# A change to a kernel

A Trainium2 kernel in Tile. Each change is traced through the code before it is run; then its result is given, and at the end why.

## The inputs

From the reference program:

~~~python
D_MODEL = 1024
BATCH = 1
SEQ = 512
DEPTH = 1
DEC_BATCH = 1
DEC_SEQ = 32
PAST_LEN = 128
CHUNK = 64
PLE_DIM = 256
M_HEADS = 4
M_INNER = 2 * D_MODEL
M_HD = M_INNER // M_HEADS
CONV_W = 4
H_EXPAND = 128
H_WIDTH = D_MODEL
H_HEADS = H_WIDTH // H_EXPAND
IN_SIZES = (M_INNER, M_INNER, M_INNER, M_HEADS, M_HEADS, H_WIDTH, H_WIDTH, H_WIDTH, H_WIDTH, D_MODEL, D_MODEL)
N_IN = 3 * M_INNER + 2 * M_HEADS + 4 * H_WIDTH + 2 * D_MODEL
EPS = 1e-6
kernel_name = 'mlstm_hgrn2_gated_stream_step'
_drawn_inputs = setup_inputs
def setup_inputs(seed: int = 0) -> dict:
    key = jax.random.key(seed)
    ks = jax.random.split(key, 32)
    nrm = lambda k, s, sc: jax.random.normal(k, s, jnp.float32) * sc
    return {
        'x_prompt': nrm(ks[0], (BATCH, SEQ, D_MODEL), 1.0),
        'x_sample': nrm(ks[1], (DEC_BATCH, DEC_SEQ, D_MODEL), 1.0),
        'state_conv': nrm(ks[2], (DEPTH, DEC_BATCH, CONV_W - 1, M_INNER), 1.0),
        'state_mlstm_C': nrm(ks[3], (DEPTH, DEC_BATCH, M_HEADS, M_HD, M_HD), 0.05),
        'state_mlstm_n': nrm(ks[4], (DEPTH, DEC_BATCH, M_HEADS, M_HD), 0.05),
        'state_mlstm_m': nrm(ks[5], (DEPTH, DEC_BATCH, M_HEADS), 1.0),
        'state_hgrn': nrm(ks[6], (DEPTH, DEC_BATCH, H_HEADS, H_EXPAND, H_EXPAND), 0.1),
        'p_prompt': nrm(ks[7], (DEPTH, BATCH, SEQ, PLE_DIM), 1.0),
        'p_sample': nrm(ks[8], (DEPTH, DEC_BATCH, DEC_SEQ, PLE_DIM), 1.0),
        'norm_g': 1.0 + nrm(ks[9], (DEPTH, D_MODEL), 0.1),
        'w_in': nrm(ks[10], (DEPTH, D_MODEL, N_IN), D_MODEL ** -0.5),
        'b_ig': nrm(ks[11], (DEPTH, M_HEADS), 0.1),
        'b_fg': jnp.linspace(3.0, 6.0, M_HEADS)[None, :] + nrm(ks[12], (DEPTH, M_HEADS), 0.1),
        'conv_w': nrm(ks[13], (DEPTH, CONV_W, M_INNER), CONV_W ** -0.5),
        'conv_b': nrm(ks[14], (DEPTH, M_INNER), 0.02),
        'w_qm': nrm(ks[15], (DEPTH, M_HEADS, M_HD, M_HD), M_HD ** -0.5),
        'w_km': nrm(ks[16], (DEPTH, M_HEADS, M_HD, M_HD), M_HD ** -0.5),
        'mnorm_g': 1.0 + nrm(ks[17], (DEPTH, M_INNER), 0.1),
        'm_skip': 1.0 + nrm(ks[18], (DEPTH, M_INNER), 0.1),
        'w_brm': nrm(ks[19], (DEPTH, M_INNER, D_MODEL), M_INNER ** -0.5),
        'hgrn_lb': nrm(ks[20], (DEPTH + 1, H_WIDTH), 0.1),
        'hnorm_g': 1.0 + nrm(ks[21], (DEPTH, H_WIDTH), 0.1),
        'w_brh': nrm(ks[22], (DEPTH, H_WIDTH, D_MODEL), H_WIDTH ** -0.5),
        'w_out': nrm(ks[23], (DEPTH, D_MODEL, D_MODEL), D_MODEL ** -0.5),
        'w_ple': nrm(ks[24], (DEPTH, PLE_DIM, D_MODEL), PLE_DIM ** -0.5),
        'w_pg': nrm(ks[25], (DEPTH, D_MODEL, D_MODEL), D_MODEL ** -0.5),
        'final_g': 1.0 + nrm(ks[26], (D_MODEL,), 0.1),
    }
def setup_inputs(seed=0):
    import zlib
    import numpy as np
    out = dict(_drawn_inputs(seed))
    spreads = {}
    factors = {'state_hgrn': 8.0, 'm_skip': 3.442}
    for name, (base, spread) in spreads.items():
        noise = np.random.default_rng([zlib.crc32(name.encode()), seed]).standard_normal(out[name].shape)
        drawn = base * np.exp(spread * noise) if base else spread * noise
        out[name] = __import__('jax').numpy.asarray(drawn.astype(out[name].dtype))
    for name, factor in factors.items():
        out[name] = (out[name] * factor).astype(out[name].dtype)
    return out
~~~

## The kernel

This version passes the check below. Parts that the changes do not touch are left out, as marked.

~~~python
from contextlib import ExitStack, nullcontext
import numpy as np
import concourse.bass as bass
import concourse.tile as tile
from concourse import mybir
from concourse._compat import with_exitstack
F32 = mybir.dt.float32
F32R = mybir.dt.float32r
I32 = mybir.dt.int32
U8 = mybir.dt.uint8
AF = mybir.ActivationFunctionType
ALU = mybir.AluOpType
P = 128
D = 1024
KD = D // P
NS = 32
NP = 512
T = NS + NP
TH = T // 2
MH = 4
HD = 512
KH = HD // P
HH = 8
NB = NP // P
VW = HD + 4
VH = VW // 2
EPS = 1e-6
NEG = -1e30
HB = NP // 2 + NS
LEVELS = (1, 2, 4, 8, 16, 32, 64)
# ... lines 31 to 36 stand in the diff
WP = 512
NRAW = 6
NSUM = 4
NPIECE = 6
AHEAD = 3
SCRATCH = 1024
RAWAHEAD = 3
STAGES = (2, 1)
WQ = 256
BRCONV = 2
# ... lines 47 to 55 left out
TAIL = (5, 4)
V_FG, V_CW, V_CB, V_MG, V_SK, V_LB, V_HG, V_CS, V_GV = 0, 8, 72, 88, 104, 120, 136, 144, 192
NV = 195
@with_exitstack
def hybrid_step(ctx: ExitStack, tc: tile.TileContext, a, o):
    nc = tc.nc
    V, S, G, PE = nc.vector, nc.scalar, nc.gpsimd, nc.tensor
    cp = ctx.enter_context(tc.tile_pool(name="cp", bufs=1))
    wp = ctx.enter_context(tc.tile_pool(name="wp", bufs=NPIECE))
# ... lines 65 to 71 stand in the diff
        return sp.tile([P, SLOT], dt, tag="s", name=name)
    def eslot(name, dt=F32):
        return sp.tile([P, SLOT], dt, tag="e", name=name, bufs=NEVAC)
    def epair(name, dt=F32):
        return sp.tile([P, 2, SLOT], dt, tag="ee", name=name, bufs=2)
    def small(name, shape, dt=F32, bufs=2, tag=None):
        return tp.tile(shape, dt, tag=tag or name, name=name, bufs=bufs)
    def two(ap):
        return ap.rearrange("p (a b) -> p a b", a=2)
    def phalves(name):
        return [pd.tile([P, 512], F32, tag="h", name=f"{name}{b}") for b in range(2)]
# ... lines 83 to 89 stand in the diff
        V.tensor_tensor(lo[:, :T], src, hi[:, :T].bitcast(F32), ALU.subtract)
        return hi, lo
    def pair_tile(name, ring):
        t = xp.tile([P, 2 * T], F32R, tag=f"x{ring}", name=name)
        return t[:, :T], t[:, T:]
    def psplit(src, name, ring):
        hi, lo = pair_tile(name, ring)
        S.copy(hi, src)
        V.tensor_tensor(lo, src, hi.bitcast(F32), ALU.subtract)
        return hi, lo
    def raw_piece(src, name):
        raw = wp.tile([P, WP], F32, tag="wr", name=name, bufs=NRAW)
        nc.sync.dma_start(raw[:, : src.shape[-1]], src)
        return raw
    made = {}
    def high_piece(raw, name):
        hi = wp.tile([P, WP], F32R, tag="wh", name=name + "h")
        S.copy(hi, raw)
# ... lines 108 to 112 left out
    def split_piece(raw, name, cols=WP, chunk=WP, eng=V):
        hi = wp.tile([P, WP], F32R, tag="wh", name=name + "h")
        lo = wp.tile([P, WP], F32R, tag="wl", name=name + "l")
        for c in range(0, cols, chunk):
            c = slice(c, min(c + chunk, cols))
            high = S.copy(hi[:, c], raw[:, c])
            low = eng.tensor_tensor(lo[:, c], raw[:, c], hi[:, c].bitcast(F32), ALU.subtract)
        made[name] = high, low
        return hi, lo
    def weight(src, name, cols=1024, eng=V, chunk=WP):
        raws = [(raw_piece(src[:, c : min(c + WP, cols)], f"{name}r{c}"), min(WP, cols - c)) for c in range(0, cols, WP)]
# ... lines 124 to 163 left out
    vec = cp.tile([P, NV], F32, name="vec")
    def pick(out, op, base, chan, step, keep, fill):
        G.memset(out, keep)
        G.affine_select(
            out=out, in_=out, compare_op=op, fill=fill, base=base, pattern=[[step, P]], channel_multiplier=chan
        )
# ... lines 170 to 184 left out
    ident = cp.tile([P, P], F32, name="ident")
    pick(ident, ALU.not_equal, 0, 1, -1, 0.0, 1.0)
    ones = cp.tile([P, 2], F32, name="ones")
    G.memset(ones, 1.0)
    zero4 = cp.tile([P, 4], F32, name="zero4")
    G.memset(zero4, 0.0)
    one4 = cp.tile([P, 4], F32, name="one4")
# ... lines 192 to 195 left out
    def rms_cols(acc, blocks, name, pc=None):
        pc = pc or paux(name + "pc")
# ... lines 198 to 200 left out
        for i, (t0, m) in enumerate(blocks):
            PE.matmul(pc[:m, 0, 2 * i : 2 * i + 2], acc[:, t0 : t0 + m], ones, start=True, stop=True)
        i = 0
        while i < n:
# ... lines 205 to 208 left out
            V.tensor_scalar(st[:m, i:j], pc[:m, 0, 2 * i : 2 * j : 2], 1.0 / D, EPS, ALU.mult, ALU.add)
# ... lines 210 to 213 left out
    def bcast(out, r, i, m):
        PE.matmul(out, r[:m, i : i + 1].to_broadcast([m, P]), ident[:m, :m], start=True, stop=True)
# ... lines 216 to 225 left out
    def conv_in(ft, acc, raw):
        ub = conv_tile(ft)
        for b, places in enumerate(conv_parts(ub)):
            for d, c in places:
                if raw:
                    V.tensor_tensor(d, acc[b][:, c], rb[:, b * TH + c.start : b * TH + c.stop], ALU.mult)
                else:
                    S.copy(d, acc[b][:, c])
# ... lines 234 to 251 left out
    uo = cp.tile([P, 16, 2, 3], F32, name="uo")
    ya_d = dr.tile([KD, P, T], F32, name="ya_d")
    ya = []
    st8 = [dict(ub=[], cc=[], cs=[], vt=[], z=[]) for _ in range(MH)]
    cmask = cp.tile([P, P], F32, name="cmask")
    pick(cmask, ALU.is_ge, 0, -1, 1, 0.0, NEG)
    anti = cp.tile([P, P], F32, name="anti")
    pick(anti, ALU.not_equal, 1 - P, 1, 1, 0.0, 1.0)
    cmask3 = cp.tile([3 * NS, NS], F32, name="cmask3")
    vone = cp.tile([3 * NS, 4], F32, name="vone")
# ... lines 262 to 272 stand in the diff
    one, other = half(0), half(1)
    def xf_sums(k):
        ring = f"x{int(k in (1, 2))}"
        h = xp.tile([P, 4, TH], F32R, tag=ring, name=f"xfh{k}")
        l = xp.tile([P, 4, TH], F32R, tag=ring, name=f"xfl{k}")
        u = cp.tile([P, T], F32, tag="lm", name=f"xu{k}")
        x11, x12 = u[:, one], u[:, other]
        x21, x22 = (tp.tile([P, TH], F32, tag="half", name=f"xv{k}{b}", bufs=3) for b in range(2))
        (h1, l1), (h2, l2) = ([t.bitcast(F32) for t in xs[i]] for i in (k, k + KD // 2))
# ... lines 282 to 288 left out
        S.copy(h[:, :2], two(u))
        V.tensor_tensor(l[:, :2], two(u), h[:, :2].bitcast(F32), ALU.subtract)
        S.copy(h[:, 2], x21)
# ... lines 292 to 296 left out
    class One:
        def __init__(self, key, unit, cut, then):
            self.key, self.unit, self.cut, self.then = key, unit, cut, then
            self.ps = None
# ... lines 301 to 319 left out
        def run(self, i):
            def go(pump=None):
                if i == 0:
                    self.ps = phalves(f"d{self.unit}")
                halves = (slice(0, self.cut), slice(self.cut, T))
                for k in (2 * i, 2 * i + 1):
                    xh, xl = xs[k]
                    for j, (x, xx) in enumerate(((0, xh), (0, xl), (1, xh))):
                        for b, c in enumerate(halves):
                            PE.matmul(
                                self.ps[b][:, : c.stop - c.start],
# ... lines 331 to 335 left out
                    if k == KD - 1:
                        self.then(self.ps)
                    yield
# ... lines 339 to 341 left out
    class Two:
# ... lines 343 to 360 left out
        def make(self, form):
            def go(raw):
                a, b = self.unit, self.other
                q = self.sums
                def add(name, x, y):
                    q[name] = wp.tile([P, WP], F32, tag="wu", name=f"w{name}{a}", bufs=NSUM)
# ... lines 367 to 377 left out
        def stages(self, form):
# ... lines 379 to 383 left out
            def add(name, x, y):
                q[name] = wp.tile([P, WP], F32, tag="wu", name=f"w{name}{a}", bufs=NSUM)
# ... lines 386 to 398 left out
            def low(raw):
                self.w[form].append(low_piece(source(raw), self.w[form][0], f"w{form}{a}"))
            return sums, high, low
# ... lines 402 to 408 left out
        def run(self, form, half, start, after):
            def go(pump=None):
                if form == "a11":
                    self.ps = phalves(f"d{self.unit}")
                    self.tiles = [d() for d in self.dests]
                ps = self.ps[half][:, :TH]
                wh, wl = self.w[form]
                for k in range(KD // 2):
                    xh, xl = self.moving(form, k)
                    c = slice(k * P, (k + 1) * P)
                    for j, (ww, xx) in enumerate(((wh, xh), (wh, xl), (wl, xh))):
                        end = k == KD // 2 - 1 and j == 2
                        PE.matmul(
                            ps, ww[:, c], xx, start=(start and k == 0 and j == 0), stop=end,
                            skip_group_check=not start,
                        )
                    if k == 1:
                        yield
                if pump is None or not pump.staged:
                    after(ps)
                else:
                    pump.late.append(lambda: after(ps))
                yield
            return go
        def keep(self, name, ps):
            t = tp.tile([P, TH], F32, tag="half", name=f"{name}{self.unit}", bufs=3)
            with tc.high_priority():
                S.copy(t, ps)
                self.t[name] = t
        def put(self, i, b, ps, t, how):
            with tc.high_priority():
                for d, c in self.tiles[i][1][b]:
                    if how == "add":
                        V.tensor_tensor(d, ps[:, c], t[:, c], ALU.add)
                    elif how == "minus":
                        V.scalar_tensor_tensor(d, ps[:, c], -1.0, t[:, c], ALU.mult, ALU.subtract)
                    else:
                        S.mul(d, ps[:, c], -1.0)
        def after1(self, ps):
            self.keep("t1", ps)
        def after6(self, ps):
            self.keep("t16", ps)
        def after7(self, ps):
            self.keep("t167", ps)
            if self.late is not None:
                self.put(1, 1, self.late, self.t["t167"], "minus")
        def after2(self, ps):
            self.put(0, 0, ps, self.t["t1"], "add")
        def after5(self, ps):
            if "t167" in self.t:
                self.put(1, 1, ps, self.t["t167"], "minus")
            else:
                self.late = ps
        def after4(self, ps):
            self.put(1, 0, ps, None, "flip")
            self.thens[1](self.tiles[1][0])
        def after3(self, ps):
            self.put(0, 1, ps, self.t["t16"], "add")
# ... lines 467 to 472 left out
    class Pump:
# ... lines 474 to 527 left out
        def prepare(self, upto):
            while self.made[0] < min(upto, len(self.order)):
                i = self.made[0]
                self.load(i)
                if self.makes[i]:
                    with tc.issue_after(self.behind.ins) if self.behind is not None else nullcontext():
                        self.makes[i](self.raw)
                self.made[0] += 1
        def steps(self):
            if self.staged:
# ... lines 538 to 540 left out
                for i, b in enumerate(self.order):
                    for _ in b[3](self):
                        if self.late:
                            self.pending = i + 2 + AHEAD
                        yield
                return
            for i, b in enumerate(self.order):
                self.prepare(i + 1 + AHEAD)
                yield from b[3](self)
        def defer(self, n, f):
            if self.staged:
                self.due.append((self.done + n, f))
            else:
                f()
# ... lines 555 to 632 left out
    def stage_gates(fg, ig):
# ... lines 634 to 636 left out
        ct = tp.tile([P, T + NS], F32, tag="bc", name="rst")
        rst = ct[:MH, :T]
        ct = tp.tile([P, T + NS], F32, tag="bc", name="d0")
        d0 = ct[:MH, :T]
        S.activation(fg, fg, AF.Identity, bias=gv[:, 1:2])
# ... lines 642 to 644 left out
        S.activation(e, e, AF.Ln, bias=1.0)
# ... lines 646 to 669 left out
        S.activation(em, em, AF.Exp, scale=-1.0)
# ... lines 671 to 688 left out
    def stage_cols(rr, wl, em, r3s):
        pc = paux("cols")
# ... lines 691 to 704 left out
    def stage_decay(h):
        bc = tp.tile([P, T + NS], F32, tag="bc", name=f"bc{h}")
        nc.sync.dma_start(bc, nm_d[h : h + 1, :].to_broadcast([P, T + NS]))
# ... lines 708 to 711 left out
        for j in range(NB):
            V.tensor_tensor(dj[j][:, :P], bc[:, NS + j * P : NS + (j + 1) * P], cmask, ALU.add)
        V.tensor_tensor(ds, bc[: 3 * NS, :NS], cmask3, ALU.add)
        for j in range(NB):
            for i in range(j, NB):
                d = dj[j][:, (i - j) * P : (i - j + 1) * P]
                src = d if i == j else bc[:, NS + i * P : NS + (i + 1) * P]
                S.activation(d, src, AF.Exp, bias=col[:, combo[(j, i)], h : h + 1])
        decayed = S.activation(ds, ds, AF.Exp, bias=cols[:, 0, h : h + 1])
        wi = cp.tile([P, NS], F32, name=f"wi{h}")
        G.tensor_copy(wi, bc[:, T : T + NS])
        st8[h].update(dj=dj, ds=ds, wi=wi, decayed=decayed)
    def triple(src, name, after=None):
        t = small(name, [P, KH, 3, NS], bufs=1)
        for f in range(KH):
            with tc.issue_after(after.ins) if after is not None else nullcontext():
                last = G.tensor_copy(t[:, f], src[f][:, :NS].rearrange("p (o t) -> p o t", o=1).to_broadcast([P, 3, NS]))
        return t.rearrange("p f o t -> p f (o t)"), last
    def stage_k(h):
        cs = st8[h]["cs"]
        kf, ks = [], []
        for u in range(2):
            w = st8[h].pop("wk", None) or weight(a["w_km"][h, u], f"wk{h}{u}", eng=V if h else G)
            for f in range(2):
# ... lines 736 to 748 left out
                S.copy(kh[:, :NP], t[:, NS:T])
                V.tensor_tensor(kl[:, :NP], t[:, NS:T], kh[:, :NP].bitcast(F32), ALU.subtract)
                ks.append((kh, kl))
        ksm, copied = triple(kf, "ksm")
        st8[h].update(kf=kf, ks=ks, ksm=ksm, copied=copied)
        return first
    def stage_q(h, u):
        t = st8[h]
        if u == 0:
            t.update(qs=[], qf=small("qf", [P, KH * NS]), qw=small("qw", [P, KH, 2, NS], F32R))
        w = t.pop("wq", None) or weight(a["w_qm"][h, u], f"wq{h}{u}")
        for f in range(2):
# ... lines 761 to 769 left out
            S.copy(t["qf"][:, i * NS : (i + 1) * NS], acc[0][:, :NS])
            for b in range(2):
                with tc.high_priority():
                    read = S.copy(qh[:, half(b)], acc[b])
                    low = V.tensor_tensor(ql[:, half(b)], acc[b], qh[:, half(b)].bitcast(F32), ALU.subtract)
            t["qs"].append((qh, ql))
        if u:
            with tc.issue_after(read.ins):
                S.activation(small("silu", [1, 2]), ident[:1, :2], AF.Silu)
        return low
    def stage_scores(h):
        dj, ds, wi, ks, ksm, qs, qf, qw = (st8[h][k] for k in ("dj", "ds", "wi", "ks", "ksm", "qs", "qf", "qw"))
        for i in range(KH):
            qt = small("qt", [P, NS])
            G.tensor_tensor(qt, qf[:, i * NS : (i + 1) * NS], wi, ALU.mult)
            G.tensor_copy(qw[:, i, 0], qt)
            G.tensor_tensor(qw[:, i, 1], qt, qw[:, i, 0].bitcast(F32), ALU.subtract)
        sh2, sl2 = slot(f"sh2{h}", F32R), slot(f"sl2{h}", F32R)
        st = []
        for j in range(NB):
            pn = paux(f"sc{h}{j}")
            n = NP - j * P
            for f in range(KH):
                for i, (x, y) in enumerate(((0, 0), (0, 1), (1, 0))):
                    PE.matmul(
                        pn[:, 0, :n],
# ... lines 796 to 800 left out
            with tc.high_priority():
                V.tensor_tensor(dj[j], pn[:, 0, :n], dj[j], ALU.mult)
# ... lines 803 to 806 left out
            with tc.high_priority():
                S.copy(sh, dj[j])
                low = V.tensor_tensor(sl, dj[j], sh.bitcast(F32), ALU.subtract)
            st.append((sh, sl))
        pn = paux(f"scs{h}")
        for f in range(KH):
            PE.matmul(
                pn[: 3 * NS, 0, :NS],
                ksm[:, f],
# ... lines 816 to 819 left out
        dss = small("dss", [3 * NS, NS], F32R)
        V.tensor_tensor(ds, pn[: 3 * NS, 0, :NS], ds, ALU.mult)
        V.tensor_copy(dss, ds)
        V.tensor_tensor(dss[2 * NS :], ds[2 * NS :], dss[2 * NS :].bitcast(F32), ALU.subtract)
        st8[h].update(st=st, dss=dss)
        return low
    def memory(h, f, kw, vv, pool=paux):
        pn = pool(f"C{h}{f}")
        pn = pn if isinstance(pn, list) else [pn[:, 0], pn[:, 1]]
        for b in range(NB):
            for j, (x, y) in enumerate(((0, 0), (0, 1), (1, 0))):
                for g in range(2):
                    PE.matmul(
                        pn[g][:, :VH],
# ... lines 834 to 838 left out
            if b < NB - 1:
                yield
        co = eslot(f"Co{h}{f}")
        with tc.high_priority():
            for g in range(2):
                S.copy(co[:, g * VH : (g + 1) * VH], pn[g][:, :VH])
        nc.sync.dma_start(o["Cp"][h, f], co[:, :VW])
        yield
    kv_d = dr.tile([2 * NB, 2, P, VW], F32, name="kv_d")
    def mchain(h, pump):
        t = st8[h]
        kf, ksm, wi = t["kf"], t["ksm"], t["wi"]
        kw = []
        for b in range(NB):
            yield 4 if h else 1
            pt = paux(f"kt{h}{b}")
            for f in range(KH):
                PE.transpose(pt[:, 0, f * P : (f + 1) * P], kf[f][:, NS + b * P : NS + (b + 1) * P], ident)
            kh, kl = slot(f"kwh{h}{b}", F32R), slot(f"kwl{h}{b}", F32R)
            wc = col[:, 10 + b, h : h + 1]
            with tc.high_priority():
                S.mul(kh[:, :HD], pt[:, 0, :], wc)
                V.scalar_tensor_tensor(kl[:, :HD], pt[:, 0, :], wc, kh[:, :HD].bitcast(F32), ALU.mult, ALU.subtract)
            kw.append((kh, kl))
        yield 4 if h else 1
        pt = paux(f"kts{h}")
        for f in range(KH):
            PE.transpose(pt[: 3 * NS, 0, f * P : (f + 1) * P], ksm[:, f], ident)
        kws = small("kws", [3 * NS, HD], F32R, bufs=1)
        wc = cols[:, 1, h : h + 1]
        with tc.high_priority():
            S.mul(kws, pt[: 3 * NS, 0, :], wc)
            lo = slice(2 * NS, 3 * NS)
            V.scalar_tensor_tensor(kws[lo], pt[lo, 0, :], wc[lo], kws[lo].bitcast(F32), ALU.mult, ALU.subtract)
# ... lines 873 to 875 left out
        def old(f):
# ... lines 877 to 881 left out
            with tc.high_priority():
                S.copy(ch[:, :VW], c0[f][:, :VW])
                V.tensor_tensor(cl[:, :VW], c0[f][:, :VW], ch[:, :VW].bitcast(F32), ALU.subtract)
            return ch, cl
        if h:
            yield max(0, max(pump.when["v", f] for f in range(KH)) - pump.done)
        vt = t["vt"]
        vv = []
        for b in range(NB):
            yield 1
            pt = paux(f"vt{h}{b}")
            for f in range(KH):
                PE.transpose(pt[:, 0, f * P : (f + 1) * P], vt[f][:, NS + b * P : NS + (b + 1) * P], ident)
            vh, vl = slot(f"vh{h}{b}", F32R), slot(f"vl{h}{b}", F32R)
            with tc.high_priority():
                S.copy(vh[:, :HD], pt[:, 0, :])
                V.tensor_tensor(vl[:, :HD], pt[:, 0, :], vh[:, :HD].bitcast(F32), ALU.subtract)
# ... lines 899 to 901 left out
        yield 1
        pt = paux(f"vts{h}")
        vsm, copied = triple(vt, "vsm", t["copied"])
        for f in range(KH):
            PE.transpose(pt[: 3 * NS, 0, f * P : (f + 1) * P], vsm[:, f], ident)
        vs = small("vs", [3 * NS, VW], F32R, bufs=1)
        with tc.high_priority():
            S.copy(vs[:, :HD], pt[: 3 * NS, 0, :])
        G.tensor_copy(vs[:, HD:VW], vone)
        lo = slice(NS, 2 * NS)
        with tc.high_priority():
            low = V.tensor_tensor(vs[lo, :HD], pt[lo, 0, :], vs[lo, :HD].bitcast(F32), ALU.subtract)
        if h == 0:
            with tc.issue_after(low.ins):
                for k in (1, 2):
                    xf[k] = xf_sums(k)
        yield 4
        olds = [old(0), old(1)]
        def new_memory(f, g):
            pn = pd.tile([P, 512], F32, tag="h", name=f"Cs{h}{f}{g}")
            v = slice(g * VH, (g + 1) * VH)
            PE.matmul(pn[:, :VH], kws[:, f * P : (f + 1) * P], vs[:, v], start=True, stop=True)
            with tc.high_priority():
                V.scalar_tensor_tensor(c0[f][:, v], c0[f][:, v], wi[:, NS - 1 : NS], pn[:, :VH], ALU.mult, ALU.add)
# ... lines 926 to 938 left out
        st, dss, qw = (t[k] for k in ("st", "dss", "qw"))
# ... lines 940 to 954 left out
        def sample():
            pn = paux(f"nm{h}{NB}")
            for f in range(KH):
                ch, cl = olds[f]
                last = f == KH - 1
                for g in range(2):
                    v = slice(g * VH, (g + 1) * VH)
                    if last:
                        PE.matmul(pn[:NS, g, :VH], dss, vs[:, v], start=False, stop=False)
                    for x, m in ((1, 1), (0, 2)) if last else ((0, 2), (1, 1)):
                        PE.matmul(
                            pn[: m * NS, g, :VH],
                            qw[:, f, :m].rearrange("p o t -> p (o t)"),
# ... lines 968 to 973 left out
            with tc.high_priority():
                S.copy(two(ysm[:NS, :VW]), pn[:NS, :, :VH])
                yl = slot(f"yl{h}")
                S.copy(two(yl[:NS, :VW]), pn[NS : 2 * NS, :, :VH])
# ... lines 978 to 980 left out
        for i in range(NB):
            if i == NB - 1:
                ysm = sample()
            pn = paux(f"nm{h}{i}")
            for j in range(i + 1):
                for q, (x, y) in enumerate(((0, 0), (0, 1), (1, 0))):
                    for g in range(2):
                        PE.matmul(
                            pn[:, g, :VH],
# ... lines 990 to 997 left out
            with tc.high_priority():
                S.copy(two(y[:, :VW]), pn[:, :, :VH])
# ... lines 1000 to 1003 left out
        with tc.high_priority():
# ... lines 1005 to 1022 left out
        hs = []
        for f in range(KH):
            yield max(GAP if f == 0 else 1, pump.when["z", f] - pump.done)
            ft = h * KH + f
            pt = paux(f"yt{ft}")
            for b in range(NB):
                PE.transpose(pt[:, 0, b * P : (b + 1) * P], yb[b][:, f * P : (f + 1) * P], ident)
            PE.transpose(pt[:, 1, :P], yb[NB][:, f * P : (f + 1) * P], ident)
# ... lines 1031 to 1034 left out
            V.scalar_tensor_tensor(c[:, NS:T], pt[:, 0, :], g, c[:, NS:T], ALU.mult, ALU.add)
            V.scalar_tensor_tensor(c[:, :NS], pt[:, 1, :NS], g, c[:, :NS], ALU.mult, ALU.add)
            V.tensor_tensor(c[:, :T], c[:, :T], z[:, :T], ALU.mult)
            hs.append(split(c[:, :T], f"hm{ft}"))
        t["hs"] = hs
    def stage_br(h):
        hs = st8[h]["hs"]
        for u in range(4):
            w = weight(a["w_brm"][h, u], f"wbm{h}{u}")
            for f in range(2):
# ... lines 1045 to 1047 left out
                acc = dense(w, f * P, 256, P, hs, f"ya{h}{u}{f}")
                for b in range(2):
                    if h == 0:
                        S.copy(y[:, half(b)], acc[b])
# ... lines 1052 to 1058 left out
    lb, lc = cp.tile([P, HH], F32, name="lb"), cp.tile([P, HH], F32, name="lc")
# ... lines 1060 to 1063 left out
        V.tensor_tensor(le[:, 0, :], l0, lm, ALU.subtract)
        V.tensor_tensor(le[:, 1, :], l1, lm, ALU.subtract)
        with tc.issue_after(decayed.ins):
            S.activation(le, le, AF.Exp)
        def rest():
            V.tensor_tensor(lm, le[:, 0, :], le[:, 1, :], ALU.add)
            V.reciprocal(lm, lm)
            V.tensor_tensor(lb, le[:, 0, :], lm, ALU.mult)
            V.tensor_tensor(lc, le[:, 1, :], lm, ALU.mult)
        return rest
# ... lines 1074 to 1088 stand in the diff
                lmask[:, i, : 2 * P].rearrange("p (b t) -> p b t", b=2),
                sxt.rearrange("p (o t) -> p o t", o=1).to_broadcast([P, 2, P]),
                float(c),
                None,
# ... lines 1093 to 1098 stand in the diff
        V.memset(warm, 0.0)
        wps = paux("warm")
        for _ in range(WARM):
            PE.matmul(wps[:, 0, :P], warm, warm, start=True, stop=True)
        acc = [phalves("u0"), phalves("u1")]
        pc = paux("r0pc")
        u2 = paux("u2")
        acc.append([u2[:, 0], u2[:, 1]])
        def products(k):
# ... lines 1108 to 1138 left out
        r = rms_cols(sq[0][:, :T], [(0, NS)] + [(NS + b * P, P) for b in range(NB)], "r0", pc)
# ... lines 1140 to 1143 left out
        pb = paux("r0pb")
        for b in range(NB):
            bcast(pb[:, 0, b * P : (b + 1) * P], r, b + 1, P)
        bcast(pb[:, 1, 0:NS], r, 0, NS)
        steps(acc[3], w3, range(U3AT, KD))
        rb = slot("rb")
        S.copy(rb[:, NS:T], pb[:, 0, :])
        S.copy(rb[:, :NS], pb[:, 1, :NS])
        conv_scale(uin[0])
        def norm(k):
            t = xt[k]
            V.scalar_tensor_tensor(t[:, :T], t[:, :T], t[:, T : T + 1], rb[:, :T], ALU.mult, ALU.mult)
            xh = cp.tile([P, T], F32R, name=f"xh{k}")
            xl = cp.tile([P, T], F32R, name=f"xl{k}")
            S.copy(xh, t[:, :T])
# ... lines 1159 to 1172 left out
        for k in range(3, KD):
            norm(k)
            norm_low(k - 1)
            if k == 5:
                for b in range(2):
                    S.copy(fg[:, half(b)], gp[b][0:4, :TH])
                    S.copy(ig[:, half(b)], gp[b][32:36, :TH])
# ... lines 1180 to 1186 left out
        vt, cc, cs, pv = [], [], [], []
        cv = [conv_first(f, uin[f]) for f in range(KH)]
        def values():
            f = len(pv)
            pv.append(dense(wv[f], 0, P, P, xs if f else x0, f"v{f}"))
            if f + 2 < KH:
                wv.append(weight(a["w_in"][18 + f], f"wv{f + 2}", eng=G, chunk=WSPLIT))
        def values_out():
            t = eslot(f"vt{len(vt)}")
            for b in range(2):
                if vt:
                    S.copy(t[:, half(b)], pv[len(vt)][b])
                else:
                    V.tensor_tensor(t[:, half(b)], pv[0][b], rb[:, half(b)], ALU.mult)
            vt.append(t)
        def silu():
# ... lines 1203 to 1205 left out
            S.copy(hi[:, :T], cc[f][:, :T])
# ... lines 1207 to 1227 left out
    NA = NP // 2
    def unrev(t):
        return t[:, HB - 1 :: -1]
    def view(t, off, dims, n=T):
        base = t[:, 0:n]
        return bass.AP(base.tensor, base.offset + off, [list(base.ap[0])] + [list(d) for d in dims])
    chunks = ((slice(P, 2 * P), 1, 0), (slice(0, P), 0, 0), (slice(HB, HB + P), 0, 1), (slice(HB + P, T), 1, 1))
    csmp, wide = slice(NA, HB), slice(NA, NA + P)
    hs = [dict() for _ in range(HH)]
    gbs, yas = [None] * KD, [None] * KD
    def units():
        def forget(h, t):
            lbc, lcc = lb[:, h : h + 1], lc[:, h : h + 1]
            kq = epair(f"hkq{h}")
            kk = kq[:, 0]
            S.activation(kk[:, :T], t[:, :T], AF.Sigmoid, scale=-1.0)
            pump.defer(1, lambda: S.activation(t[:, :T], t[:, :T], AF.Sigmoid))
            pump.defer(2, lambda: S.mul(kk[:, :T], kk[:, :T], lcc))
            pump.defer(3, lambda: S.activation(t[:, :T], t[:, :T], AF.Identity, scale=lcc, bias=lbc))
            hs[h].update(tf=t, kk=kk, kq=kq)
        def query(h, t):
            qq = hs[h]["kq"][:, 1]
            S.activation(t[:, :T], t[:, :T], AF.Silu)
            hs[h].update(q0=t, qq=qq)
            tf = hs[h]["tf"]
            pump.defer(2, lambda: V.tensor_tensor(qq[:, :T], t[:, :T], tf[:, :T], ALU.mult))
        def turned(t):
            return t, (
                ((t[:, HB - 1 : HB - 1 - TH : -1], slice(0, TH)),),
                ((t[:, HB - 1 - TH :: -1], slice(0, HB - TH)), (t[:, HB:T], slice(HB - TH, TH))),
            )
        def value(h, t):
            hs[h]["ii"] = t
        def gate(h, t):
            S.activation(t[:, :T], t[:, :T], AF.Silu)
            hs[h]["gg"] = t
        def merge_a(f, t):
# ... lines 1265 to 1267 left out
            pump.defer(2, lambda: V.tensor_tensor(y, y, t[:, :T], ALU.mult))
# ... lines 1269 to 1272 left out
        for h in range(HH):
            yield Two(
# ... lines 1275 to 1279 left out
            yield Two(
# ... lines 1281 to 1285 left out
        for f in range(0, KD, 2):
            yield pair("ga", f, 80 + f, lambda f: plain(eslot(f"ga{f}")), merge_a)
            yield pair("gb", f, 88 + f, lambda f: plain(eslot(f"gb{f}")), merge_b)
    hgrn = units()
    with tc.manual_schedule(engines={mybir.EngineType.PE}):
        for h in range(MH):
            if h:
                stage_decay(h)
            else:
                values_out()
                st8[0].update(vt=vt, cc=cc, cs=cs)
                pump = Pump(fill(0))
                pump.to(EARLY)
# ... lines 1299 to 1308 left out
            low = stage_q(h, 1)
            if h == 0:
                pump.behind = low
            else:
                pump = Pump(fill(h))
                pump.to(2)
            low = stage_scores(h)
            if h == 0:
                with tc.issue_after(low.ins):
                    for k in (0, 3):
                        xf[k] = xf_sums(k)
                    lower_bounds()
            pump.run(mchain(h, pump))
            pump.end()
            if h < MH - 1:
                last = stage_br(h)
            if h == 0:
# ... lines 1326 to 1337 stand in the diff
        def keys(c):
            km = tp.tile([P, NA], F32, tag="vs", name=f"km{h}{c}", bufs=1)
            S.copy(
                km.rearrange("p (n j c) -> p n j c", j=2, c=c),
                view(kk, HB, ((2 * c, NA // (2 * c)), (c - HB, 2), (1, c))),
            )
            return km
        for li, c in enumerate(LEVELS):
            smp = c < NS
            n = HB if smp else NA
# ... lines 1348 to 1380 stand in the diff
            old = told.shape[-1]
            sides = ((0, nb, 1, 0, 0), (HB, na, 0, old - 2 * na, nb))
            for lo, m, first, to, _ in sides:
                x = view(kq.rearrange("p x t -> p (x t)"), lo + first * c, ((SLOT + (c if first == 0 else -c), 2), (2 * c, m), (1, c)))
                t = view(told, to + 1 - first, ((1 if first else -1, 2), (2, m), (0, c)), old)
                V.tensor_tensor(x, x, t, ALU.mult)
            if li + 1 < len(LEVELS):
                km = keys(LEVELS[li + 1])
            if old == 2 * (nb + na):
                t = told.rearrange("p (n t) -> p n t", t=2)
                V.tensor_tensor(tn, t[:, :, 0], t[:, :, 1], ALU.mult)
            else:
                for _, m, _, to, o_ in sides:
# ... lines 1394 to 1415 stand in the diff
    def advance(h, at):
        for o, k in PIECES:
            if k == at and 0 <= h - 1 - o < HH:
                next(rest[h - 1 - o], None)
# ... lines 1420 to 1475 stand in the diff
                S.activation(osq, ov[:, b * P : (b + 1) * P], AF.Square, accum_out=hv[:, b : b + 1])
            else:
                S.activation(osq[:NS], osb[:NS], AF.Square, accum_out=hv[:NS, NB : NB + 1])
        def scale(b):
            if b < NB:
                S.mul(ov[:, b * P : (b + 1) * P], ov[:, b * P : (b + 1) * P], hr[:, b : b + 1])
            else:
                S.mul(osb[:NS], osb[:NS], hr[:NS, NB : NB + 1])
        pump.small[1] += [lambda b=b: square(b) for b in range(NB + 1)]
        yield 1
        while pump.small[1]:
            pump.trickle(1)
        pump.small[0] += [lambda: V.tensor_scalar(hv, hv, 1.0 / P, EPS, ALU.mult, ALU.add)] + rsqrt_steps(hr, hv, P, 5)
        yield 1
        while pump.small[0]:
            pump.trickle(0)
        pump.small[1] += [lambda b=b: scale(b) for b in range(NB + 1)]
        hs[h].update(ov=ov, osb=osb)
        yield 1
        while pump.small[1]:
            pump.trickle(1)
# ... lines 1497 to 1510 stand in the diff
    with tc.manual_schedule(engines={mybir.EngineType.PE}):
        pump = Pump(list(hgrn), staged=True)
        stage_br(MH - 1)
    with tc.manual_schedule(engines={mybir.EngineType.Activation, mybir.EngineType.DVE, mybir.EngineType.PE}):
        for h in range(HH):
            pump.to(pump.when["q", h] + START if h else LEAD)
            pump.run(chain(h))
        for h in (HH, HH + 1):
            for at in range(2 * len(LEVELS)):
# ... lines 1520 to 1525 stand in the diff
        nc.sync.dma_start(t[:, :T], a["pT"][k])
        ps_.append(split(t[:, :T], f"ps{k}"))
    def ple_units(n):
        for f in range(len(ple), len(ple) + n):
            w = weight(a["w_ple"][f], f"wple{f}", cols=2 * P)
            acc = dense(w, 0, P, P, ps_, f"ple{f}")
            t = slot(f"pleo{f}")
            for b in range(2):
                S.copy(t[:, half(b)], acc[b])
# ... lines 1535 to 1538 left out
    for f in range(KD):
# ... lines 1540 to 1546 left out
        S.copy(yh, t[:, :T])
# ... lines 1548 to 1562 left out
    def pg_unit(b, f):
        c = slice(b * TH, (b + 1) * TH)
        w = weight(a["w_pg"][f], f"wp{b}{f}")
        ps = pd.tile([P, 512], F32, tag="h", name=f"pg{b}{f}")[:, :TH]
        for k, (xh, xl) in enumerate(h1s):
            for j, (x, xx) in enumerate(((0, xh), (0, xl), (1, xh))):
                PE.matmul(
                    ps, part(w, k * P, P, x), xx[:, c], start=(k == 0 and j == 0), stop=(k == KD - 1 and j == 2)
                )
        t = eslot(f"pg{b}{f}")
        S.activation(t[:, :TH], ps, AF.Sigmoid)
# ... lines 1574 to 1580 left out
    def norm_bcast(b, r):
        pb = paux(f"r1pb{b}")
        for i, (t0, m) in enumerate(blocks):
            bcast(pb[:, 0, t0 : t0 + m], r, i, m)
        return pb
    def norm_out(b, pb):
        c = slice(b * TH, (b + 1) * TH)
        for f in range(KD):
            t = h1[f][:, c]
            V.scalar_tensor_tensor(t, t, vcol(V_FG + f), pb[:, 0, :TH], ALU.mult, ALU.mult)
            nc.sync.dma_start(o["y"][f, :, c], t)
    def memories():
        for f in range(KH):
            yield from memory(MH - 1, f, kw, vv, phalves)
# ... lines 1595 to 1628 left out
def kernel(**inputs):
# ... lines 1630 to 1640 left out
    gv[:MH] = np.stack([x["b_ig"][0], x["b_fg"][0], x["state_mlstm_m"][0, 0]], axis=1)
# ... lines 1642 to 1651 left out
    arrays = {
        "sxt": (np.arange(P)[:, None] ^ np.arange(P)[None, :]).astype(np.float32),
# ... lines 1654 to 1659 left out
        "w_qm": np.stack([_units(x["w_qm"][0, h], 256) for h in range(MH)]),
        "w_km": np.stack([_units(x["w_km"][0, h], 256) for h in range(MH)]),
        "w_brm": np.stack([_units(x["w_brm"][0, h * HD : (h + 1) * HD], 256) for h in range(MH)]),
# ... lines 1663 to 1699 left out
~~~

## The check

Each version is built for the chip and then run in the instruction-level simulator with its race detector on. The run must end, and the outputs must be finite and agree with the reference within bounds. A version can fail by a data race, a semaphore race, a deadlock, NaN or inf, wrong values, a read of memory that it has not written, or a refusal by the build. The simulator fills memory that was never written with NaN and refuses most reads of bytes that still belong to an earlier tile. Tile gives a tile its slot at its first write; tiles of one tag take their slots in the order in which the code first writes them, while other ready work may be reordered; a deadlock over slots is found when the kernel is built. The race detector takes semaphore waits and drains, with what follows from them, as order. Queue order serves between TensorE's matmuls and transposes, except in the row-tile case below; on another engine it does not order a compute instruction's write after an earlier compute instruction's read, whatever the distance. It also counts as data races, when nothing orders them, two engines on one PSUM bank and 32-partition quadrant, reads included; two matmuls from different row tiles of one tiling mode into one bank and quadrant; and two Pool instructions in which different Q7 cores both read or both write the same 16 partitions, the cores being counted from each operand's start partition. A wait on an engine's compute instruction covers its earlier compute instructions. Most reads of SBUF or PSUM bytes last written under another tensor's name are refused, padding included.

## Change 1, to the kernel above

~~~diff
--- before.py
+++ after.py
@@ -31,6 +31,7 @@
 GAP = 20
 STEPS = (4, 4, 4, 4, 4, 4, 4)
 START = 2
+APART = 2
 SLOT = 550
 NSLOT = 26
 NEVAC = 8
@@ -65,7 +66,16 @@
     xp = ctx.enter_context(tc.tile_pool(name="xp", bufs=KD // 2))
     sp = ctx.enter_context(tc.tile_pool(name="sp", bufs=NSLOT))
     tp = ctx.enter_context(tc.tile_pool(name="tp", bufs=2))
-    pa = ctx.enter_context(tc.tile_pool(name="pa", bufs=2, space=bass.MemoryType.PSUM))
+    psum = {}
+    def aux_pool(name, bufs):
+        if psum:
+            psum["stack"].close()
+        psum["stack"] = ExitStack()
+        psum["a"] = psum["stack"].enter_context(
+            tc.tile_pool(name=name, bufs=bufs, space=bass.MemoryType.PSUM, side="right", reuse_waits="tile")
+        )
+    aux_pool("pa", 2)
+    ctx.callback(lambda: psum["stack"].close())
     dr = ctx.enter_context(tc.tile_pool(name="dr", bufs=1, space=bass.MemoryType.DRAM))
     pd = ctx.enter_context(tc.tile_pool(name="pd", bufs=4, space=bass.MemoryType.PSUM))
     def slot(name, dt=F32):
@@ -83,7 +93,9 @@
     def half(b):
         return slice(b * TH, (b + 1) * TH)
     def paux(name):
-        return pa.tile([P, 2, 512], F32, tag="a", name=name)
+        return psum["a"].tile([P, 2, 512], F32, tag="a", name=name)
+    def pone(name):
+        return psum["a"].tile([P, 512], F32, tag="b", name=name)
     def split(src, name):
         hi, lo = slot(name + "h", F32R), slot(name + "l", F32R)
         S.copy(hi[:, :T], src)
@@ -262,11 +274,13 @@
     for i in range(3):
         G.tensor_copy(cmask3[i * NS : (i + 1) * NS], cmask[:NS, :NS])
         G.tensor_copy(vone[i * NS : (i + 1) * NS], (one4, zero4, one4)[i][:NS])
-    tri = cp.tile([P, 2, P], F32, name="tri")
-    pick(tri[:, 0, :], ALU.is_ge, 0, 1, -1, 1.0, 0.0)
-    pick(tri[:, 1, :], ALU.is_gt, 0, -1, 1, 1.0, 0.0)
+    low = cp.tile([P, HB], F32, name="low")
+    for b in range(2):
+        pick(low[:, b * P : (b + 1) * P], ALU.is_ge, 0, 1, -1, 1.0, 0.0)
+    G.memset(low[:, 2 * P :], 0.0)
+    G.tensor_copy(low[:NS, 2 * P :], low[:NS, :NS])
     sxt = cp.tile([P, P], F32, name="sxt")
-    dmask = cp.tile([P, HB], U8, name="dmask")
+    up = cp.tile([P, 2 * P], U8, name="up")
     def masks():
         t = cp.tile([P, T], F32, tag="lm", name="lmask")
         return t[:, :T].bitcast(U8)[:, : len(LEVELS) * HB].rearrange("p (l t) -> p l t", l=len(LEVELS))
@@ -1074,15 +1088,6 @@
     def level_masks():
         lmask = masks()
         nc.sync.dma_start(sxt, a["sxt"])
-        G.memset(dmask, 0.0)
-        V.tensor_scalar(
-            dmask[:, : 2 * P].rearrange("p (b t) -> p b t", b=2),
-            sxt.rearrange("p (o t) -> p o t", o=1).to_broadcast([P, 2, P]),
-            0.0,
-            None,
-            ALU.is_equal,
-        )
-        V.tensor_scalar(dmask[:NS, 2 * P :], sxt[:NS, :NS], 0.0, None, ALU.is_equal)
         G.memset(lmask[:, :, 2 * P :], 0.0)
         for i, c in enumerate(LEVELS):
             V.tensor_scalar(
@@ -1093,6 +1098,14 @@
                 ALU.is_ge,
             )
             V.tensor_scalar(lmask[:NS, i, 2 * P :], sxt[:NS, :NS], float(c), None, ALU.is_ge)
+        pick(sxt, ALU.is_gt, 0, -1, 1, 1.0, 0.0)
+        V.tensor_scalar(
+            up.rearrange("p (b t) -> p b t", b=2),
+            sxt.rearrange("p (o t) -> p o t", o=1).to_broadcast([P, 2, P]),
+            1.0,
+            None,
+            ALU.is_equal,
+        )
         return lmask
     with tc.manual_schedule(engines={mybir.EngineType.Activation, mybir.EngineType.DVE, mybir.EngineType.PE}):
         warm = small("warm", [P, P], bufs=1, tag="vsm")
@@ -1326,12 +1339,19 @@
                 with tc.issue_after(last.ins):
                     lmask = level_masks()
     nc.scalar.dma_start(o["u"], uo)
-    diag = small("diag", [P, 2, P], bufs=1, tag="ksm")
-    G.memset(diag, 0.0)
+    aux_pool("pb", 4)
+    ats = [tp.tile([P, NA + P], F32, tag="bc", name=f"at{i}") for i in range(2)]
+    kits = [small(f"kit{i}", [P, 2, P], tag="qw") for i in range(2)]
+    osbs = [small(f"osb{i}", [P, P], tag="osb") for i in range(2)]
+    hvs = [small(f"hv{i}", [P, 5], tag="hv") for i in range(2)]
+    for i in range(2):
+        G.memset(ats[i][:, NA:], 0.0)
+        G.memset(kits[i], 0.0)
+        G.memset(osbs[i], 0.0)
+        G.memset(hvs[i], 1.0)
     def chain(h):
         tf, kk, q0, qq, kq = (hs[h][k] for k in ("tf", "kk", "q0", "qq", "kq"))
-        at = tp.tile([P, NA + P], F32, tag="bc", name=f"at{h}")
-        G.memset(at, 0.0)
+        at = ats[h % 2]
         told = tf[:, :T]
         ttmp, base = q0, 0
         tsmp = None
@@ -1348,33 +1368,37 @@
             if li == 0:
                 km = keys(c)
             if li == 0:
-                yield STEPS[li] // 2
+                yield STEPS[li]
                 advance(h, 0)
-                yield STEPS[li] - STEPS[li] // 2
-                pn = paux(f"pd{h}")
+                pn = pone(f"pd{h}0"), pone(f"pd{h}1")
                 for j in range(2):
                     for b in range(2):
                         x = slice(j * HB + b * P, j * HB + (b + 1) * P)
-                        PE.matmul(pn[:, j, b * P : (b + 1) * P], kk[:, x], q0[:, x], start=True, stop=True)
-                PE.matmul(pn[:, 0, NA:HB], kk[:, wide], q0[:, csmp], start=True, stop=True)
-                with tc.high_priority():
-                    V.copy_predicated(at[:, :HB], dmask, pn[:, 0, :HB])
-                    V.copy_predicated(diag.rearrange("p b t -> p (b t)"), dmask[:, :NA], pn[:, 1, :NA])
+                        PE.matmul(pn[j][:, b * P : (b + 1) * P], kk[:, x], q0[:, x], start=True, stop=True)
+                PE.matmul(pn[0][:, NA:HB], kk[:, wide], q0[:, csmp], start=True, stop=True)
+                S.copy(at[:, :NA], pn[0][:, :NA])
+                S.copy(at[:NS, NA:HB], pn[0][:NS, NA:HB])
+                aa = tp.tile([P, 2, P], F32, tag="kws", name=f"aa{h}", bufs=2)
+                V.tensor_tensor(
+                    aa,
+                    pn[1][:, :NA].rearrange("p (b t) -> p b t", b=2),
+                    ident.rearrange("p (o t) -> p o t", o=1).to_broadcast([P, 2, P]),
+                    ALU.mult,
+                )
             else:
-                yield STEPS[li] // 2
+                yield STEPS[li]
                 advance(h, 2 * li)
-                yield STEPS[li] - STEPS[li] // 2
-            pn = paux(f"pl{h}{c}")
+            pn = pone(f"pl{h}{c}")
             for b in range(2):
                 PE.matmul(
-                    pn[:, 0, b * P : (b + 1) * P],
+                    pn[:, b * P : (b + 1) * P],
                     km[:, b * P : (b + 1) * P],
                     view(qq, b * P, ((2 * c, P // (2 * c)), (HB + c, 2), (1, c))),
                     start=True,
                     stop=True,
                 )
             if smp:
-                PE.matmul(pn[:, 0, NA:HB], kk[:, wide], qq[:, csmp], start=True, stop=True)
+                PE.matmul(pn[:, NA:HB], kk[:, wide], qq[:, csmp], start=True, stop=True)
             pump.flush()
             nb, na = n // (2 * c), NA // (2 * c)
             tn = ttmp[:, base : base + nb + na]
@@ -1394,22 +1418,16 @@
                     t = told[:, to : to + 2 * m].rearrange("p (n t) -> p n t", t=2)
                     V.tensor_tensor(tn[:, o_ : o_ + m], t[:, :, 0], t[:, :, 1], ALU.mult)
             with tc.high_priority():
-                V.copy_predicated(at[:, :n], lmask[:, li, :n], pn[:, 0, :n])
+                V.copy_predicated(at[:, :n], lmask[:, li, :n], pn[:, :n])
             base += nb + na
             if c == NS // 2:
                 tsmp = tn[:, nb - 1 : nb]
             told = tn
             advance(h, 2 * li + 1)
-        aa = tp.tile([P, 2, 2, P], F32, tag="kws", name=f"aa{h}", bufs=1)
-        for j in range(2):
-            G.tensor_tensor(
-                aa[:, j],
-                at[:, :NA].rearrange("p (b t) -> p b t", b=2),
-                tri[:, j : j + 1, :].to_broadcast([P, 2, P]),
-                ALU.mult,
-            )
-        G.tensor_tensor(at[:NS, NA:HB], at[:NS, NA:HB], tri[:NS, 0, :NS], ALU.mult)
-        G.tensor_tensor(aa[:, 1], aa[:, 1], diag, ALU.add)
+        def apart():
+            V.copy_predicated(aa.rearrange("p b t -> p (b t)"), up, at[:, :NA])
+            V.tensor_tensor(at[:, :HB], at[:, :HB], low, ALU.mult)
+        pump.defer(APART, apart)
         hs[h].update(at=at, aa=aa, told=told, tsmp=tsmp)
         rest.append(tail(h))
     rest = []
@@ -1420,56 +1438,57 @@
     def tail(h):
         tf, kk, qq, ii, at, aa, told, tsmp = (hs[h][k] for k in ("tf", "kk", "qq", "ii", "at", "aa", "told", "tsmp"))
         kt, it = kk[:, :NP], ii[:, :NP]
-        kit = small("kit", [P, 2, P], tag="qw")
-        kts, its = kit[:, 0], kit[:, 1]
-        G.memset(kit, 0.0)
+        kts, its = kits[h % 2][:, 0], kits[h % 2][:, 1]
+        ps = None
         s0 = small("s0", [P, P], tag="qf")
         nc.sync.dma_start(s0, a["S0"][h])
-        for n, src, dst, dss in ((0, ii, it, its), (1, kk, kt, kts)):
-            pt = paux(f"ht{h}")
+        for src, dst in ((ii, it), (kk, kt)):
+            pt = pone(f"ht{h}")
             for b, (c, _, _) in enumerate(chunks):
-                PE.transpose(pt[:, 0, b * P : (b + 1) * P], src[:, c], ident)
-            PE.transpose(pt[:NS, 1, :P], src[:, csmp], ident)
-            S.copy(dst, pt[:, 0, :])
-            S.copy(dss[:NS], pt[:NS, 1, :P])
+                PE.transpose(pt[:, b * P : (b + 1) * P], src[:, c], ident)
+            if src is ii:
+                ps = pone(f"hs{h}")
+                for n, x in ((1, ii), (0, kk)):
+                    PE.transpose(ps[:NS, n * P : (n + 1) * P], x[:, csmp], ident)
+            S.copy(dst, pt)
+            if src is ii:
+                S.copy(two(kits[h % 2].rearrange("p a b -> p (a b)"))[:NS], two(ps[:NS, : 2 * P]))
             yield 1
-        pu = paux(f"su{h}")
+        pu, pv = pone(f"su{h}"), pone(f"sv{h}")
         for b in range(NB):
             c = slice(b * P, (b + 1) * P)
-            PE.matmul(pu[:, 0, c], kt[:, c], it[:, c], start=True, stop=True)
-        PE.matmul(pu[:, 1, :P], kts, its, start=True, stop=True)
+            PE.matmul(pu[:, c], kt[:, c], it[:, c], start=True, stop=True)
+        PE.matmul(pv[:, :P], kts, its, start=True, stop=True)
         sb = tf
-        S.copy(sb[:, :P], pu[:, 0, :P])
+        S.copy(sb[:, :P], pu[:, :P])
         yield 1
         for b, ti in ((1, 0), (2, 2), (3, 3)):
             V.scalar_tensor_tensor(
                 sb[:, b * P : (b + 1) * P],
                 sb[:, (b - 1) * P : b * P],
                 told[:, ti : ti + 1],
-                pu[:, 0, b * P : (b + 1) * P],
+                pu[:, b * P : (b + 1) * P],
                 ALU.mult,
                 ALU.add,
             )
         nc.sync.dma_start(o["Sp"][h], sb[:, (NB - 1) * P : NP])
         sn = small("sn", [P, P], bufs=1)
-        V.scalar_tensor_tensor(sn, s0, tsmp, pu[:, 1, :P], ALU.mult, ALU.add)
+        V.scalar_tensor_tensor(sn, s0, tsmp, pv[:, :P], ALU.mult, ALU.add)
         nc.sync.dma_start(o["Ss"][h], sn)
         yield 1
-        po = paux(f"ho{h}")
+        po, pq = pone(f"ho{h}"), pone(f"hp{h}")
         for b, (c, i, j) in enumerate(chunks):
             d = slice(b * P, (b + 1) * P)
-            PE.matmul(po[:, 0, d], aa[:, j, i, :], it[:, d], start=True, stop=(b == 0))
+            PE.matmul(po[:, d], (aa if j else at[:, :NA].rearrange("p (b t) -> p b t", b=2))[:, i, :], it[:, d], start=True, stop=(b == 0))
             if b:
-                PE.matmul(po[:, 0, d], qq[:, c], sb[:, (b - 1) * P : b * P], start=False, stop=True)
-        PE.matmul(po[:, 1, :P], at[:, wide], its, start=True, stop=False)
-        PE.matmul(po[:, 1, :P], qq[:, wide], s0, start=False, stop=True)
+                PE.matmul(po[:, d], qq[:, c], sb[:, (b - 1) * P : b * P], start=False, stop=True)
+        PE.matmul(pq[:, :P], at[:, wide], its, start=True, stop=False)
+        PE.matmul(pq[:, :P], qq[:, wide], s0, start=False, stop=True)
         ov = slot(f"ov{h}")
-        osb = small("osb", [P, P])
-        G.memset(osb, 0.0)
-        S.copy(ov[:, :NP], po[:, 0, :])
-        S.copy(osb[:NS], po[:NS, 1, :P])
-        hv, hr = small("hv", [P, 5]), small("hr", [P, 5])
-        V.memset(hv, 1.0)
+        osb = osbs[h % 2]
+        S.copy(ov[:, :NP], po)
+        S.copy(osb[:NS], pq[:NS, :P])
+        hv, hr = hvs[h % 2], small("hr", [P, 5])
         osq = small("osq", [P, P], bufs=1, tag="vsm")
         def square(b):
             if b < NB:
@@ -1497,14 +1516,14 @@
         finish(h)
     def finish(h):
         ov, osb, gg = (hs[h][k] for k in ("ov", "osb", "gg"))
-        pt = paux(f"hoT{h}")
+        pt, pq = pone(f"hoT{h}"), pone(f"hoS{h}")
         for b, (_, _, j) in enumerate(chunks):
-            PE.transpose(pt[:, 0, b * P : (b + 1) * P], ov[:, b * P : (b + 1) * P], ident if j else anti)
-        PE.transpose(pt[:, 1, :P], osb, anti)
+            PE.transpose(pt[:, b * P : (b + 1) * P], ov[:, b * P : (b + 1) * P], ident if j else anti)
+        PE.transpose(pq[:, :P], osb, anti)
         g = vcol(V_HG + h)
         ob = slot(f"ob{h}")
-        V.scalar_tensor_tensor(ob[:, NS:T], pt[:, 0, :], g, gg[:, NS:T], ALU.mult, ALU.mult)
-        V.scalar_tensor_tensor(ob[:, :NS], pt[:, 1, P - NS : P], g, gg[:, :NS], ALU.mult, ALU.mult)
+        V.scalar_tensor_tensor(ob[:, NS:T], pt, g, gg[:, NS:T], ALU.mult, ALU.mult)
+        V.scalar_tensor_tensor(ob[:, :NS], pq[:, P - NS : P], g, gg[:, :NS], ALU.mult, ALU.mult)
         obf.append(ob)
         hs[h].clear()
     obf = []
@@ -1520,6 +1539,7 @@
                 pump.to(pump.done + 2)
                 advance(h, at)
         pump.end()
+    aux_pool("pc", 2)
     ps_, ple = [], []
     for k in range(2):
         t = slot(f"p{k}")
~~~

### Trace

1. Hunks in diff order.
- Constant `APART = 2` is added.
- `pa` becomes `aux_pool`, which closes the previous auxiliary PSUM pool and opens another. "pa" has 2 bufs, "pb" 4, "pc" 2.
- `paux` reads `psum["a"]`, and `pone` makes one-bank tiles under tag "b".
- `tri` and `dmask` go. `low` [P, 288] F32 and `up` [P, 256] U8 come, both in `cp`.
- `level_masks` drops the dmask writes, reuses `sxt` as a strict triangle and writes `up`.
- `diag` and the per-head memset of `at` go. `ats`, `kits`, `osbs` and `hvs` are made in pairs and cleared once.
- `chain` takes `ats[h % 2]`, fills it by `S.copy`, makes `aa` (tag "kws", bufs=2) from PSUM times `ident`, and defers `apart`.
- `tail` and `finish` use `pone` tiles in place of `paux` halves.
- `aux_pool("pc", 2)` precedes the PLE part.

2. PSUM banks. `pd` has 4 bufs of 512 fp32, so 4 banks. "pa" has 2 × 2 banks, "pb" 4 × 1 and "pc" 2 × 2. Each auxiliary pool fills 4 banks, 8 in total, which is exactly the PSUM. Within `pone`, the largest tile is [P, 512] F32, 2048 bytes. `pn[0]` takes columns 0..287, `po` 0..511, `ps` 0..255 on 32 rows. Each fits one bank.

3. Does `at` lose its zeros? For head 0, `S.copy(at[:, :NA], pn[0][:, :NA])` writes all 128 rows of columns 0..255, and `S.copy(at[:NS, NA:HB], ...)` writes rows 0..31 of 256..287. Rows 32..127 of 256..287 and all of 288..383 stay zero from `G.memset(ats[i][:, NA:], 0.0)`. The level writes use `lmask[:, li, 2P:]`, cleared by `G.memset(lmask[:, :, 2 * P :], 0.0)` and then set only in `[:NS]`, so those rows are never replaced. Head 2 finds them still zero.

4. Are unmasked products harmful? Now every entry of kk·q0 lands in `at`, not just the diagonal. At li = 0, c = 1, `lmask` is true where s xor t ≥ 1, so each off-diagonal entry is replaced at the first level; at c = 64 only xor ≥ 64 is replaced again. The diagonal, xor 0, keeps the first copy. The result matches what the old dmask kept.

5. The second triangle. `aa` begins as pn[1] times `ident`: the diagonal, zeros elsewhere. `pick(sxt, ALU.is_gt, 0, -1, 1, 1.0, 0.0)` carries the arguments the old `tri[:, 1, :]` had, and `up` is that equal to 1.0. `copy_predicated(aa, up, at[:, :NA])` puts the scores into the strict triangle, before `at` itself is masked. The arithmetic is the old `at * tri1 + diag`. `pick` rewrites `sxt` after the level comparisons on Vector have read it; Tile orders this write after those reads.

6. What does the deferred function multiply by? The line is `V.tensor_tensor(at[:, :HB], at[:, :HB], low, ALU.mult)`. `apart` sits in `chain`, which sits in `hybrid_step`. Neither `apart` nor `chain` assigns `low`, so it is a free name resolved in `hybrid_step` when `apart` runs. Its first binding there is `low = cp.tile([P, HB], F32, name="low")`, and the triangle is written at that point.

7. Is that binding still in force when heads run? In the `for h in range(MH)` loop, at the level of `hybrid_step` itself, stand `low = stage_q(h, 1)` and `low = stage_scores(h)`. These bind the same Python variable.
- h = 0: `stage_q` returns its last `V.tensor_tensor(...)`, an instruction handle; `pump.behind = low` keeps it. Then `low = stage_scores(0)`, and `tc.issue_after(low.ins)` uses its `.ins`.
- h = 1: both are rebound again.
- h = 3: `stage_scores(3)` returns `low = V.tensor_tensor(sl, dj[j], sh.bitcast(F32), ALU.subtract)` for j = 3.

After the loop the printed lines bind `ats`, `kits`, `osbs`, `hvs`, `rest`, `obf` and `pump`, among others, none of them `low`. The `low` names in `split_piece`, `stage_q`, `stage_scores`, `mchain` and `Two.stages` are locals of those functions and neither restore nor disturb it.

8. Follow head 0 of `chain`. After the seven levels, `pump.defer(APART, apart)` on a staged pump appends to `due`, run at two units later. `apart` then issues the `copy_predicated`, which is well formed, and next calls `tensor_tensor` with an instruction handle as second input. That handle carries `.ins`; it is not an access pattern and has no partition or free dimensions for the operand. The call has no tensor to encode, so tracing stops there, before scheduling or simulation. Should a left-out line rebind `low` to the tile this would not happen; no printed line does.

9. Remaining places, briefly. `kits` takes 256 floats under "qw", the size of the [P, 4, 2, 32] tiles. `hvs` is cleared once, and the in-place `hv * 1/P + EPS` drives rows 32..127 of column 4 from 1 towards about 1e-6 over four uses; finite and positive, and `S.mul` scales only `osb[:NS]`. `osbs` rows 32..127 stay zero, since copies and scaling write `[:NS]`.

10. `aa` uses tag "kws" with bufs=2 where `kws` used bufs=1. The Trainium skill does not say how a builder treats this, so nothing is rested on it. `aa` reads PSUM for one input and SBUF `ident` for the other, within the PSUM page's rule that VectorE takes at most one tensor input from PSUM. In `tail` at most four `pone` tiles are named in close sequence (`su`, `sv`, `ho`, `hp`), and `pu` and `pv` are read before `po` is evacuated. No cycle shows in the printed lines.

11. Weighing. The masks, zeros and banks hold up in the printed code. The one decisive fault is the name `low`: a mask tile made early is replaced by instruction handles in the head loop, and the deferred multiply receives a handle. It occurs on every schedule, since it happens while the kernel is being traced. The forecast is a failed build at the first `apart`.

Verdict before the run: the build refuses it (chance of passing: 4 in 100).

### Result

The version was refused by the build.

~~~text
AssertionError: In a pool, same tags must have the same bufs, align_bytes and offset, but bufs 2 != 1 or align_bytes 32 != 32 or offset None != None for kws
  line 1704, in kernel: hybrid_step(tc, ins, res)
  line 1536, in hybrid_step: pump.run(chain(h))
  line 581, in run: for n in chain:
  line 1381, in chain: aa = tp.tile([P, 2, P], F32, tag="kws", name=f"aa{h}", bufs=2)
~~~

## Trying a fix

The message compares two requests for tag "kws" in pool `tp`: the new `aa` asks for bufs 2, while `kws = small("kws", ..., bufs=1)` in `mchain` asked for 1; alignment and offset agree. The pool outlives both, so the change's `aa` line sets it off. Two buffers are wanted without changing either tag's count. `aa` needs 1024 bytes per partition; "kws" holds 2048 and "ksm", free since `diag` went, holds 1536. Alternating heads between these one-buffer tags gives two slots. Raising `kws` to two would cost another 2048 bytes. The same run of `chain` would next meet the fault of trace steps 7 and 8: `low = stage_scores(h)` rebinds the mask's name before `apart` reads it. The freed name `tri` keeps the mask tile apart from those handles.

~~~diff
--- before.py
+++ after.py
@@ -275,9 +275,9 @@
         G.tensor_copy(cmask3[i * NS : (i + 1) * NS], cmask[:NS, :NS])
         G.tensor_copy(vone[i * NS : (i + 1) * NS], (one4, zero4, one4)[i][:NS])
-    low = cp.tile([P, HB], F32, name="low")
+    tri = cp.tile([P, HB], F32, name="tri")
     for b in range(2):
-        pick(low[:, b * P : (b + 1) * P], ALU.is_ge, 0, 1, -1, 1.0, 0.0)
-    G.memset(low[:, 2 * P :], 0.0)
-    G.tensor_copy(low[:NS, 2 * P :], low[:NS, :NS])
+        pick(tri[:, b * P : (b + 1) * P], ALU.is_ge, 0, 1, -1, 1.0, 0.0)
+    G.memset(tri[:, 2 * P :], 0.0)
+    G.tensor_copy(tri[:NS, 2 * P :], tri[:NS, :NS])
     sxt = cp.tile([P, P], F32, name="sxt")
     up = cp.tile([P, 2 * P], U8, name="up")
@@ -1379,5 +1379,5 @@
                 S.copy(at[:, :NA], pn[0][:, :NA])
                 S.copy(at[:NS, NA:HB], pn[0][:NS, NA:HB])
-                aa = tp.tile([P, 2, P], F32, tag="kws", name=f"aa{h}", bufs=2)
+                aa = tp.tile([P, 2, P], F32, tag=("kws", "ksm")[h % 2], name=f"aa{h}", bufs=1)
                 V.tensor_tensor(
                     aa,
@@ -1427,5 +1427,5 @@
         def apart():
             V.copy_predicated(aa.rearrange("p b t -> p (b t)"), up, at[:, :NA])
-            V.tensor_tensor(at[:, :HB], at[:, :HB], low, ALU.mult)
+            V.tensor_tensor(at[:, :HB], at[:, :HB], tri, ALU.mult)
         pump.defer(APART, apart)
         hs[h].update(at=at, aa=aa, told=told, tsmp=tsmp)
~~~

Both tags keep one buffer, and head h + 2 reuses the slot of head h, as a ring of two would. The old one-buffer `aa` was written at the end of each chain, so its predecessor's output products likely precede that point. `tri` stays a tile. What remains is risk hidden by the early refusal: slot order over four PSUM tiles, the left-out pump running `apart` before `tail` needs it, and 96 more bytes of constants. These weigh less than the two cured faults. Chance of passing: 77 in 100.

The patched version passed the check.

The pass bears out that the equal counts lift the refusal, and the patched version was not run on a chip. The patch cures the fault for the check: `aa` keeps two alternating slots and gives up no part of the change. "The same run of `chain` would next meet the fault" is inexact: that run only defers `apart`. The renaming of the mask was not tested alone. The forecast's slot order rested on left-out lines.

## Why change 1 failed

All tiles of one tag in one pool must ask for the same `bufs`, `align_bytes` and `offset`; that rule comes from the message, and here only `bufs` differed. It is applied at the tile call, during tracing. Before the change every user of the tag asked for one buffer, and that protected these lines.

A second rule was broken, though no run reached it: a name that a nested function takes from its enclosing function has the value bound last before the call, so the mask's name must not be bound to something else before the last call that reads it.

On a chip. The build refuses this version, so no program exists and nothing reaches a chip.

The trace in hindsight. The trace reached a build refusal by a wrong cause: steps 6 to 8 decided on the name `low`. Step 8, "tracing stops there", is false: tracing stopped earlier, at the `aa` tile call in the `li == 0` branch of the first chain. Step 11, "The one decisive fault is the name `low`" and "at the first `apart`", is false for the same reason. Step 10 saw both buffer counts, then "nothing is rested on it"; the message settles that doubt. The rebinding of `low` by `stage_scores` is real in the printed code, but its effect was not run; in the patched version the rebinding remains and no longer touches the mask, which is `tri`. The timing "two units later" in step 8 rests on left-out pump lines.

To carry over. When a change reuses a pool tag, compare its `bufs`, `align_bytes` and `offset` with those of every other tile of that tag in that pool, including tiles made through a helper; the builder refuses a mismatch at the tile call.
